# Gated-MLP spatial mixing during the key and value projection: use of PSUM bank 0 and its place in the VectorE and TensorE slot order

A Trainium2 kernel in raw Bass, reviewed for correctness before it was run.

## The reference

~~~python
import jax
import jax.numpy as jnp
from jax import lax
import numpy as np
D_MODEL = 1024
BATCH = 1
SEQ = 128
DEPTH = 2
DEC_BATCH = 1
DEC_SEQ = 1024
PAST_LEN = 128
GRID_W = 64
HEAD_DIM = 64
ATT_HEADS = 8
ATT_KV_HEADS = 2
ATT_GROUP = ATT_HEADS // ATT_KV_HEADS
ATT_WIDTH = ATT_HEADS * HEAD_DIM
KV_WIDTH = ATT_KV_HEADS * HEAD_DIM
M_HEADS = 4
M_DIM = 64
M_WIDTH = M_HEADS * M_DIM
G_GROUPS = 4
G_WIDTH = D_MODEL - ATT_WIDTH - M_WIDTH
CHUNK = 128
Q_BLOCK = 128
D_FF = 4 * D_MODEL
ROPE_BASE = 10000.0
EPS = 1e-6
DEEPNORM_ALPHA = (2 * DEPTH) ** 0.25
DEEPNORM_BETA = (8 * DEPTH) ** -0.25
PROJ_SIZES = (ATT_WIDTH, KV_WIDTH, KV_WIDTH, M_WIDTH, M_WIDTH, M_WIDTH, M_WIDTH, 4 * M_HEADS, G_WIDTH, G_WIDTH)
PROJ_WIDTH = ATT_WIDTH + 2 * KV_WIDTH + 4 * M_WIDTH + 4 * M_HEADS + 2 * G_WIDTH
kernel_name = "hybrid_diffusion_prefix_step"
def layer_norm(x, g, b):
    xf = x.astype(jnp.float32)
    mu = jnp.mean(xf, axis=-1, keepdims=True)
    var = jnp.mean(jnp.square(xf - mu), axis=-1, keepdims=True)
    y = (xf - mu) * lax.rsqrt(var + EPS) * g.astype(jnp.float32) + b.astype(jnp.float32)
    return y.astype(x.dtype)
def rms_norm(x, g):
    xf = x.astype(jnp.float32)
    y = xf * lax.rsqrt(jnp.mean(jnp.square(xf), axis=-1, keepdims=True) + EPS) * g.astype(jnp.float32)
    return y.astype(x.dtype)
def rope_1d(x, ang):
    cos = jnp.cos(ang)[None, :, None, :]
    sin = jnp.sin(ang)[None, :, None, :]
    xa, xb = jnp.split(x.astype(jnp.float32), 2, axis=-1)
    return jnp.concatenate([xa * cos - xb * sin, xa * sin + xb * cos], axis=-1).astype(x.dtype)
def axial_rope(x, rows):
    r, cidx = jnp.meshgrid(jnp.arange(rows, dtype=jnp.float32), jnp.arange(GRID_W, dtype=jnp.float32), indexing='ij')
    n_freq = HEAD_DIM // 4
    inv = ROPE_BASE ** (-jnp.arange(n_freq, dtype=jnp.float32) / n_freq)
    ang_r = r.reshape(-1)[:, None] * inv[None, :]
    ang_c = cidx.reshape(-1)[:, None] * inv[None, :]
    half = HEAD_DIM // 2
    return jnp.concatenate([rope_1d(x[..., :half], ang_r), rope_1d(x[..., half:], ang_c)], axis=-1)
def blocked_attention(q, k, v):
    B, T = q.shape[0], q.shape[1]
    nb = T // Q_BLOCK
    qb = q.reshape(B, nb, Q_BLOCK, ATT_KV_HEADS, ATT_GROUP, HEAD_DIM).transpose(1, 0, 2, 3, 4, 5)
    scale = HEAD_DIM ** -0.5
    def one_block(qblk):
        s = jnp.einsum('bqkgd,bskd->bkgqs', qblk, k).astype(jnp.float32) * scale
        p = jax.nn.softmax(s, axis=-1).astype(v.dtype)
        return jnp.einsum('bkgqs,bskd->bqkgd', p, v)
    o = lax.map(one_block, qb)
    return o.transpose(1, 0, 2, 3, 4, 5).reshape(B, T, ATT_WIDTH)
def mlstm_scan(q, k, v, ig, lf, state):
    B, T, H, D = q.shape
    nc = T // CHUNK
    to_c = lambda a: a.reshape(B, nc, CHUNK, H, D).transpose(1, 0, 3, 2, 4)
    to_cg = lambda a: a.reshape(B, nc, CHUNK, H).transpose(1, 0, 3, 2)
    mask = jnp.tril(jnp.ones((CHUNK, CHUNK), dtype=bool))
    def step(carry, inp):
        C, n, m = carry
        qc, kc, vc, ic, fc = inp
        b = jnp.cumsum(fc, axis=-1)
        logw = jnp.where(mask, b[..., :, None] - b[..., None, :] + ic[..., None, :], -jnp.inf)
        m_t = jnp.maximum(b + m[..., None], jnp.max(logw, axis=-1))
        w = jnp.exp(logw - m_t[..., None])
        s = jnp.einsum('bhtd,bhsd->bhts', qc, kc) * w
        inter = jnp.exp(b + m[..., None] - m_t)
        num = jnp.einsum('bhts,bhse->bhte', s, vc) + inter[..., None] * jnp.einsum('bhtd,bhde->bhte', qc, C)
        den = jnp.sum(s, axis=-1) + inter * jnp.einsum('bhtd,bhd->bht', qc, n)
        h = num / jnp.maximum(jnp.abs(den), jnp.exp(-m_t))[..., None]
        m_new = m_t[..., -1]
        decay = jnp.exp(b[..., -1] + m - m_new)
        wk = jnp.exp(b[..., -1:] - b + ic - m_new[..., None])
        C_new = decay[..., None, None] * C + jnp.einsum('bhs,bhsd,bhse->bhde', wk, kc, vc)
        n_new = decay[..., None] * n + jnp.einsum('bhs,bhsd->bhd', wk, kc)
        return (C_new, n_new, m_new), h
    state = tuple(s.astype(jnp.float32) for s in state)
    final, hs = lax.scan(step, state, (to_c(q), to_c(k), to_c(v), to_cg(ig), to_cg(lf)))
    return hs.transpose(1, 0, 3, 2, 4).reshape(B, T, H, D), final
def mlstm_bidir(q, k, v, o_pre, gates, state_f, state_b):
    B, T = q.shape[0], q.shape[1]
    flip = lambda a: jnp.flip(a, axis=1)
    h_f, st_f = mlstm_scan(q, k, v, gates[:, :, 0], jax.nn.log_sigmoid(gates[:, :, 1]), state_f)
    h_b, st_b = mlstm_scan(flip(q), flip(k), flip(v), flip(gates[:, :, 2]),
                           flip(jax.nn.log_sigmoid(gates[:, :, 3])), state_b)
    h = (h_f + flip(h_b)).reshape(B, T, M_WIDTH)
    return jax.nn.sigmoid(o_pre.astype(jnp.float32)) * h, st_f, st_b
def gmlp_spatial(u, v, ln_g, ln_b, ws, bs):
    B, T, _ = v.shape
    vn = layer_norm(v, ln_g, ln_b)
    vr = vn.reshape(B, T // CHUNK, CHUNK, G_GROUPS, G_WIDTH // G_GROUPS)
    s = jnp.einsum('gts,bcsgd->bctgd', ws, vr) + bs.T[None, None, :, :, None]
    return u * s.reshape(B, T, G_WIDTH)
def modulation(cv, w_mod, b_mod):
    return (jax.nn.silu(cv) @ w_mod + b_mod)[:, None, :]
def trunk_layer(x, mod, p, ctx=None):
    (w_in, q_g, k_g, gate_b, gln_g, gln_b, g_ws, g_bs, w_out, ln1_g, ln1_b, w_ff1, w_ff2, ln2_g, ln2_b) = p
    sh1, sc1, g1, sh2, sc2, g2 = jnp.split(mod, 6, axis=-1)
    B, T, _ = x.shape
    h = x * (1 + sc1) + sh1
    z = h @ w_in
    splits = np.cumsum(PROJ_SIZES)[:-1].tolist()
    qa, ka, va, qm, km, vm, om, gm, ug, vg = jnp.split(z, splits, axis=-1)
    qa = rms_norm(qa.reshape(B, T, ATT_HEADS, HEAD_DIM), q_g)
    ka = rms_norm(ka.reshape(B, T, ATT_KV_HEADS, HEAD_DIM), k_g)
    va = va.reshape(B, T, ATT_KV_HEADS, HEAD_DIM)
    qm = qm.reshape(B, T, M_HEADS, M_DIM).astype(jnp.float32)
    km = km.reshape(B, T, M_HEADS, M_DIM).astype(jnp.float32) * (M_DIM ** -0.5)
    vm = vm.reshape(B, T, M_HEADS, M_DIM).astype(jnp.float32)
    gates = gm.reshape(B, T, 4, M_HEADS).astype(jnp.float32) + gate_b.astype(jnp.float32)
    if ctx is None:
        q_att, k_all, v_all = qa, ka, va
        zero = (jnp.zeros((B, M_HEADS, M_DIM, M_DIM), jnp.float32),
                jnp.zeros((B, M_HEADS, M_DIM), jnp.float32),
                jnp.zeros((B, M_HEADS), jnp.float32))
        st_f, st_b = zero, zero
    else:
        k_c, v_c, st_f, st_b = ctx
        rows = T // GRID_W
        q_att = axial_rope(qa, rows)
        k_all = jnp.concatenate([k_c.astype(x.dtype), axial_rope(ka, rows)], axis=1)
        v_all = jnp.concatenate([v_c.astype(x.dtype), va], axis=1)
    att = blocked_attention(q_att, k_all, v_all)
    m_out, st_f_new, st_b_new = mlstm_bidir(qm, km, vm, om, gates, st_f, st_b)
    g_out = gmlp_spatial(ug, vg, gln_g, gln_b, g_ws, g_bs)
    y = jnp.concatenate([att, m_out.astype(x.dtype), g_out], axis=-1) @ w_out
    x = layer_norm(DEEPNORM_ALPHA * x + g1 * y, ln1_g, ln1_b)
    h2 = x * (1 + sc2) + sh2
    f = jnp.square(jax.nn.relu(h2 @ w_ff1)) @ w_ff2
    x = layer_norm(DEEPNORM_ALPHA * x + g2 * f, ln2_g, ln2_b)
    if ctx is None:
        return x, (ka, va, st_f_new, st_b_new)
    return x, None
def setup_inputs(seed: int = 0) -> dict:
    key = jax.random.key(seed)
    ks = jax.random.split(key, 32)
    nrm = lambda k, shape, s: jax.random.normal(k, shape, jnp.float32) * s
    D = D_MODEL
    gate_off = jnp.array([0.0, 3.0, 0.0, 3.0], jnp.float32)[None, :, None]
    return {
        "x_prompt": nrm(ks[0], (BATCH, SEQ, D), 1.0),
        "x_sample": nrm(ks[1], (DEC_BATCH, DEC_SEQ, D), 1.0),
        "c": nrm(ks[2], (DEC_BATCH, D), 1.0),
        "cache_attn_k": nrm(ks[3], (DEC_BATCH, DEPTH, PAST_LEN, ATT_KV_HEADS, HEAD_DIM), 1.0),
        "cache_attn_v": nrm(ks[4], (DEC_BATCH, DEPTH, PAST_LEN, ATT_KV_HEADS, HEAD_DIM), 1.0),
        "state_mlstm_C": nrm(ks[5], (DEC_BATCH, DEPTH, 2, M_HEADS, M_DIM, M_DIM), 0.1),
        "state_mlstm_n": nrm(ks[6], (DEC_BATCH, DEPTH, 2, M_HEADS, M_DIM), 0.1),
        "state_mlstm_m": nrm(ks[7], (DEC_BATCH, DEPTH, 2, M_HEADS), 0.5),
        "c_ctx": nrm(ks[8], (D,), 1.0),
        "w_mod": nrm(ks[9], (DEPTH, D, 6 * D), 0.5 * D ** -0.5),
        "b_mod": nrm(ks[10], (DEPTH, 6 * D), 0.1),
        "w_in": nrm(ks[11], (DEPTH, D, PROJ_WIDTH), D ** -0.5),
        "q_norm_g": 1.0 + nrm(ks[12], (DEPTH, HEAD_DIM), 0.1),
        "k_norm_g": 1.0 + nrm(ks[13], (DEPTH, HEAD_DIM), 0.1),
        "mlstm_gate_b": gate_off + nrm(ks[14], (DEPTH, 4, M_HEADS), 0.3),
        "gmlp_ln_g": 1.0 + nrm(ks[15], (DEPTH, G_WIDTH), 0.1),
        "gmlp_ln_b": nrm(ks[16], (DEPTH, G_WIDTH), 0.02),
        "gmlp_ws": nrm(ks[17], (DEPTH, G_GROUPS, CHUNK, CHUNK), CHUNK ** -0.5),
        "gmlp_bs": 1.0 + nrm(ks[18], (DEPTH, G_GROUPS, CHUNK), 0.1),
        "w_out": nrm(ks[19], (DEPTH, D, D), DEEPNORM_BETA * D ** -0.5),
        "ln1_g": 1.0 + nrm(ks[20], (DEPTH, D), 0.1),
        "ln1_b": nrm(ks[21], (DEPTH, D), 0.02),
        "w_ff1": nrm(ks[22], (DEPTH, D, D_FF), D ** -0.5),
        "w_ff2": nrm(ks[23], (DEPTH, D_FF, D), DEEPNORM_BETA * D_FF ** -0.5),
        "ln2_g": 1.0 + nrm(ks[24], (DEPTH, D), 0.1),
        "ln2_b": nrm(ks[25], (DEPTH, D), 0.02),
    }
def reference(x_prompt, x_sample, c, cache_attn_k, cache_attn_v, state_mlstm_C, state_mlstm_n, state_mlstm_m,
              c_ctx, w_mod, b_mod, w_in, q_norm_g, k_norm_g, mlstm_gate_b, gmlp_ln_g, gmlp_ln_b, gmlp_ws, gmlp_bs,
              w_out, ln1_g, ln1_b, w_ff1, w_ff2, ln2_g, ln2_b):
    xp, xs = x_prompt, x_sample
    ks_, vs_, Cs_, ns_, ms_ = [], [], [], [], []
    for l in range(DEPTH):
        p = (w_in[l], q_norm_g[l], k_norm_g[l], mlstm_gate_b[l], gmlp_ln_g[l], gmlp_ln_b[l], gmlp_ws[l],
             gmlp_bs[l], w_out[l], ln1_g[l], ln1_b[l], w_ff1[l], w_ff2[l], ln2_g[l], ln2_b[l])
        mod_ctx = modulation(c_ctx[None, :], w_mod[l], b_mod[l])
        xp, (k_l, v_l, sf, sb) = trunk_layer(xp, mod_ctx, p)
        ks_.append(k_l)
        vs_.append(v_l)
        Cs_.append(jnp.stack([sf[0], sb[0]], axis=1))
        ns_.append(jnp.stack([sf[1], sb[1]], axis=1))
        ms_.append(jnp.stack([sf[2], sb[2]], axis=1))
        mod_lat = modulation(c, w_mod[l], b_mod[l])
        ctx = (cache_attn_k[:, l], cache_attn_v[:, l],
               (state_mlstm_C[:, l, 0], state_mlstm_n[:, l, 0], state_mlstm_m[:, l, 0]),
               (state_mlstm_C[:, l, 1], state_mlstm_n[:, l, 1], state_mlstm_m[:, l, 1]))
        xs, _ = trunk_layer(xs, mod_lat, p, ctx)
    new_attn_k = jnp.stack(ks_, axis=1)
    new_attn_v = jnp.stack(vs_, axis=1)
    new_mlstm_C = jnp.stack(Cs_, axis=1)
    new_mlstm_n = jnp.stack(ns_, axis=1)
    new_mlstm_m = jnp.stack(ms_, axis=1)
    return (xp, xs, new_attn_k, new_attn_v, new_mlstm_C, new_mlstm_n, new_mlstm_m)
_drawn_inputs = setup_inputs
def setup_inputs(seed=0):
    import zlib
    import numpy as np
    out = dict(_drawn_inputs(seed))
    spreads = {}
    factors = {'cache_attn_k': 8.0,
     'cache_attn_v': 8.0,
     'state_mlstm_C': 8.0,
     'state_mlstm_n': 8.0,
     'state_mlstm_m': 8.0,
     'q_norm_g': 8.0,
     'gmlp_ln_g': 3.964,
     'gmlp_ln_b': 8.0,
     'gmlp_bs': 4.636}
    for name, (base, spread) in spreads.items():
        noise = np.random.default_rng([zlib.crc32(name.encode()), seed]).standard_normal(out[name].shape)
        drawn = base * np.exp(spread * noise) if base else spread * noise
        out[name] = jnp.asarray(drawn.astype(out[name].dtype))
    for name, factor in factors.items():
        out[name] = (out[name] * factor).astype(out[name].dtype)
    return out
~~~

## The kernel before

This version failed with a data race:

~~~text
PsumBankConflict: PSUM bank conflict (core 0): PE WRITE(ps) and the earlier DVE READ(ps) both use PSUM bank 0, partitions 0-31, and nothing orders them: the earlier instruction is DVE instruction #296 and engine PE is only synchronized with DVE instructions through #295. Two engines may not access one 2048-byte PSUM bank within the same 32-partition quadrant at the same time, reads included and whether or not their bytes overlap (here partitions 0-127 on DVE and 0-127 on PE): the bank is one single-ported RAM per partition and the hardware does not arbitrate. On trn2 the NEFF runs to completion and NRT reports TRAINIUM_NC_ERROR_TYPE_PSUM_COLLISION (NRT_EXEC_COMPLETED_WITH_ERR, code 1004), a colliding read can return corrupted data and a colliding Activation or DVE write is mostly dropped; measured for every pairing of a PE write, an Activation read or write and a DVE read or write in one block, clean across quadrants and across banks. Order the two with a semaphore wait, or put them on different banks. (neuron-cc's scheduler fences such pairs, in a pass concourse does not run; Tile serializes the accesses to each PSUM bank.)
Prior Instruction I-6720 : DVE TensorTensor wait:S[gm_ps]>=1 out=[dt.float32@hh_96_set+256:[[512, 128], [1, 256]]] in=[dt.float32@ps_set:[[4096, 128], [1, 256]], dt.float32@bst_105_set:[[4, 128], [1, 4], [0, 64]]] op=AluOpType.add 
[cut]
~~~

Parts that the change does not touch are left out, as marked.

~~~python
from contextlib import ExitStack
import numpy as np
import concourse.bass as bass
from concourse import mybir
ALU = mybir.AluOpType
ACT = mybir.ActivationFunctionType
AX = mybir.AxisListType
F32 = mybir.dt.float32
F32R = mybir.dt.float32r
P = 128
D = 1024
KT = D // P
SEQ = 128
DEC_SEQ = 1024
NS = DEC_SEQ // P
NT = NS + 1
TOK = NT * P
GRP = 3 * P
NL = 2
HD = 64
HQ, HKV = 8, 2
HG = HQ // HKV
MH = 4
FF = 4 * D
HC = 4 * P
NFF = FF // HC
W = 512
EPS = 1e-6
M_SCALE = HD ** -0.5
ALPHA = (2 * NL) ** 0.25
NEG = -1e30
ZQM, ZKM, ZVM, ZOM, ZUG = 0, 256, 512, 768, 1024
ZW = 1280
ZQ, ZK, ZV = 0, 0, 128
SLOTS = 8
G_IN, G_OUT, G_FF = 5, 2, 2 * NFF
GROUPS = G_IN + G_OUT + G_FF
RAW = 4
ROWS = 36
VE = HD + 1
PV = 2 * VE
NG = 2 * NT
N_E = 2 * (NS * NT + 1)
SCORES_AT = {1: 1, 3: 2, 6: 3}
PREP = ((0, 1), (), (2,), ())
PASSES = 6
FREED = (1, 1, 2, 2, 6, 6, 6, 5, 5)
N_P = 2 * NS * PASSES + 2
N_A = 2 * NS * 3
START = 8
NSLOT = 11
NCH = 4
CHUNKS = NL * 3 * NCH
HALVES = ((0, 1, 2, 3), (6, 7, 8, 9), (4, 5, 10, 11))
Z_CHUNKS = {0: (0, 1, 2), 1: (3, 4), 2: (5, 6, 7)}
M_ROWS = 3 * NCH
TURNED_CHUNKS = range(G_IN + G_OUT + 2, G_IN + G_OUT + 2 + 3 * NCH, 2)
FF_CHUNKS = 2
# ... lines 59 to 75 left out
RING = ring_order()
AT = {e: i for i, e in enumerate(RING)}
C_ID, C_MF, C_MB, C_BM, C_SEL, C_SELP = 0, 128, 256, 384, 514, 514 + 8
NCONST = C_SELP + 4 * 128
# ... lines 80 to 89 left out
FIRST_ORDER = ((0, 0), (1, 0), (0, 1), (1, 1), (0, 2), (1, 2)) + tuple((m, g) for m in (2, 3) for g in range(3))
# ... lines 91 to 125 left out
def build(nc, x_in, cond, w_mod, m_slots, b_mod, b_cols, w_slots, consts, rope, cache_k, cache_v, state0, row_in,
          qk_g, gln, ws_t, bs_t, ln_gb, ln_cols, y_out, k_out, v_out, c_out, n_out, m_out):
    zq_dram = nc.dram_tensor("zq_dram", (NT, P, W), F32, kind="Internal").ap()
    zk_dram = nc.dram_tensor("zk_dram", (NT, P, 2 * P), F32, kind="Internal").ap()
    sc_dram = nc.dram_tensor("sc_dram", (D * 2,), F32, kind="Internal").ap()
    gate_dram = nc.dram_tensor("gate_dram", (NL, 2, 2, 2, W), F32, kind="Internal").ap()
    with ExitStack() as ctx:
# ... lines 133 to 208 left out
        hh = put("hh", [2, MH, HD])
        stg = put("stg", [2, W])
        selc = put("selc", [2 * MH])
        selr = put("selr", [2 * MH], F32R)
        mrow = put("mrow", [5, NT], rows=ROWS)
        dec = put("dec", [8, 2, 2])
        den = put("den", [2, 2, MH])
        wst = put("wst", [4, P])
        glnb = put("glnb", [2, 256])
        bst = put("bst", [4])
# ... lines 219 to 287 left out
        ps = ctx.enter_context(nc.psum_tensor("ps", [P, 8, 512], F32))
        def sem(name):
            return ctx.enter_context(nc.semaphore(name))
        names = """passed const_ld mk_done mod_b_ld mod_b0_ld mod_st mod_ready silu_e mod_ps mod_row mod_tp mod_col phase_end
# ... lines 292 to 295 left out
            u_v u_kw u_ps u_done m_st m_tp m_qk m_D m_S m_w m_sw m_num m_og m_fin st_out
            sp_out0 sp_out1 kva_ld kvb_ld zq_ld zq_rest gm_ld gm_vn gm_ps gm_done k_ones
            at_ld v_st m_read kd_done kd_ps k_hi k_lo kv_out
            qd_done q_ps q_hi_done q_lo_done s_ps mx_done dg_done st_ps ex_done sum_done pv_done mb_ps mb_done
# ... lines 300 to 302 left out
        S = dict((n, sem(n)) for n in names)
# ... lines 304 to 307 left out
        X_BANKS = ((3, 4), (5, 7))
        N_BANKS = ((0, 1), (2, 6))
        T_BANKS = ((4, 5), (6, 7))
        G_BANK, FIRST_BANK = (2, 5), (0, 3)
# ... lines 312 to 437 left out
        def _(pool):
# ... lines 439 to 470 left out
            for L in range(NL):
# ... lines 472 to 483 left out
                pool.dma_start(selp[:], consts[:, C_SELP:C_SELP + 4 * P].rearrange("p (a b) -> p a b", b=P)).then_inc(S["ml_ld"], 16)
                pool.dma_start(wst[:], ws_t[L]).then_inc(S["gm_ld"], 16)
                pool.dma_start(bst[:], bs_t[L]).then_inc(S["gm_ld"], 16)
                pool.dma_start(glnb[:], gln[L]).then_inc(S["gm_ld"], 16)
# ... lines 488 to 510 left out
                for t in range(NT):
                    pool.wait_ge(S["kv_in"], NT * L + t + 1)
                    power(ss[:, t, HQ:HQ + HKV + 1]).then_inc(S["kv_rs"], 1)
                    pool.wait_ge(S["gm_vn"], NT * L + t + 1)
                    spill(t, stg[:, t % 2, 0:2 * P], zk_dram[t])
                    if t == 3:
                        pool.wait_ge(S["cs_ready"], L + 1)
# ... lines 518 to 521 left out
                    if t == NS:
                        pool.dma_start(k_out[L], stg[:, t % 2, 0:P]).then_inc(S["kv_out"], 16)
                        pool.dma_start(v_out[L], stg[:, t % 2, P:2 * P]).then_inc(S["kv_out"], 16)
                for t in range(NT):
                    pool.wait_ge(S["z_done"], START + 45 * L + 36 + t + 1)
                    if t == 1:
                        pool.wait_ge(S["sp_out0"], 16 * (NT * L + 5))
                        pool.wait_ge(S["sp_out1"], 16 * (NT * L + 4))
                    spill(NT + t, stg[:, (NT + t) % 2], zq_dram[t])
                    pool.wait_ge(S["q_in"], NT * L + t + 1)
                    power(ss[:, t, 0:HQ]).then_inc(S["q_rs"], 1)
# ... lines 533 to 573 left out
                def step(t, g, nk, pk, nn, prep):
                    G, E, B, A = counts(L, t, g)
# ... lines 576 to 641 left out
        def _(act):
# ... lines 643 to 687 left out
            def turned_m(L, n):
                N = NT * L + n
# ... lines 690 to 696 left out
            def weights(L, n, d):
                N = NT * L + n
# ... lines 699 to 710 left out
            for L in range(NL):
# ... lines 712 to 782 left out
                for s_ in range(2 * NT):
# ... lines 784 to 794 left out
                    bank = 1 if s_ < NT or not t else t % 2
                    z_tile(L, 3 + s_ // NT, t, stg[:, s_ % 2], ps[:, bank, :])
                    weights(L, s_ // 2, s_ % 2)
                def values_in():
# ... lines 799 to 829 left out
                def step(t, g, nk, pk, nn, prep):
                    G, E, B, A = counts(L, t, g)
# ... lines 832 to 924 left out
        def _(dve):
# ... lines 926 to 1000 left out
            for L in range(NL):
# ... lines 1002 to 1041 left out
                N = DEC_SEQ
# ... lines 1043 to 1113 left out
                def keys_in(t):
                    st = stg[:, t % 2]
                    dve.wait_ge(S["z_done"], START + 45 * L + 27 + t + 1)
                    dve.bn_stats(st6[:, t, 0], st[:, 2 * P:W])
# ... lines 1118 to 1121 left out
                    dve.drain()
                    k2 = ss[:, t, HQ:HQ + HKV]
                    dve.tensor_scalar(k2, k2, 1.0 / HD, EPS, ALU.mult, ALU.add)
                    dve.tensor_scalar(ss[:, t, 10:11], mv[:, t, 1:2], EPS, None, ALU.add).then_inc(S["kv_in"], 1)
                def keys_normed(t):
                    k, v = stg[:, t % 2, 0:P].rearrange("p (a b) -> p a b", b=HD), stg[:, t % 2, 2 * P:W]
                    if t == 0:
                        dve.wait_ge(S["gm_ld"], 64 * L + 64)
                    dve.wait_ge(S["kv_rs"], NT * L + t + 1)
                    dve.scalar_tensor_tensor(v, v, mv[:, t, 0:1], glnb[:, 0], ALU.subtract, ALU.mult)
                    dve.tensor_tensor(k, k, b2(ss[:, t, HQ:HQ + HKV], HD), ALU.mult)
                    dve.drain()
                    dve.scalar_tensor_tensor(v, v, ss[:, t, 10:11], glnb[:, 1], ALU.mult, ALU.add)
                    dve.tensor_tensor(k, k, spread(gk[:], HKV), ALU.mult).then_inc(S["gm_vn"], 1)
                states(NS, 10, 10)
                keys_in(0)
                dve.wait_ge(S["cs_ld"], 16 * L + 16)
                dve.wait_ge(S["ml_zero"], 3 * L + 3)
                dve.drain()
                tmp = hn[:].rearrange("p a b c -> p (a b c)")[:, 0:4 * VE].rearrange("p (a b) -> p a b", b=VE)
                flat = lambda ap: ap.rearrange("p a b c -> p (a b) c")
                for i in range(NS):
                    if i == 2:
                        keys_normed(0)
                    dve.tensor_tensor(tmp, flat(cs[:, i]), b2(dec[:, i].rearrange("p a b -> p (a b)"), VE), ALU.mult)
                    dve.drain()
                    ins = dve.tensor_tensor(flat(cs[:, i + 1]), flat(cs[:, i + 1]), tmp, ALU.add)
                    dve.drain()
                ins.then_inc(S["cs_ready"], 1)
                def keys_turned(t0, t1):
                    m_ = t1 - t0
                    k = z[:, t0:t1, 0:P].rearrange("p a (b c) -> p a b c", c=HD)
                    for v in range(HKV):
                        for r in range(2):
                            h_ = slice(r * HD // 2, (r + 1) * HD // 2)
                            k4, d4, s4 = (ap[:, :, h_].rearrange("p a (b c) -> p a b c", b=2)
                                          for ap in (k[:, :, v], ktmp[:, 0:m_, v], z[:, t0:t1, W + HD:W + 2 * HD]))
                            dve.tensor_tensor(d4, k4[:, :, ::-1, :], s4, ALU.mult)
                    dve.drain()
                    dve.tensor_tensor(k, k, z[:, t0:t1, W:W + HD].unsqueeze(2).broadcast_to([P, m_, HKV, HD]), ALU.mult)
                    dve.drain()
                    dve.tensor_tensor(k, k, ktmp[:, 0:m_], ALU.add).then_inc(S["kd_done"], 1)
                    dve.drain()
                def weighted(n):
                    N = NT * L + n
                    wt_ = wts[n % 2]
                    dve.wait_ge(S["m_S"], START + N + 1)
                    dve.wait_ge(S["m_w"], START + 2 * N + 2)
                    for d in range(2):
                        ins = dve.tensor_tensor(wt_[:, d].rearrange("p a b -> p (a b)"), ps[:, 2, :],
                                                wt_[:, d].rearrange("p a b -> p (a b)"), ALU.mult)
                    ins.then_inc(S["m_sw"], 1)
                def output_gate(n):
                    og_ = ogs[n % 2]
                    dve.wait_ge(S["m_og"], NT * L + n + 1)
                    dve.tensor_scalar(og_[:], og_[:], 1.0, None, ALU.add)
                    dve.drain()
                    dve.reciprocal(og_[:], og_[:])
                def numbers_read(n):
                    N = NT * L + n
                    dve.wait_ge(S["m_num"], START + N + 1)
                    v = lambda b: ps[:, b, 0:2 * PV].rearrange("p (a b) -> p a b", b=VE)
                    pairs = ps[:, 6:8, 0:2 * PV].rearrange("p e (d a b) -> p d a e b", d=2, b=VE)
                    for d in range(2):
                        dve.tensor_tensor(hn[:, d].rearrange("p (a e) b -> p a e b", e=2), pairs[:, d],
                                          b2(cols[:, n, 2, d].rearrange("p (a e) -> p a e", e=2), VE), ALU.mult)
                    dve.drain()
                    for d in range(2):
                        ins = dve.tensor_tensor(hn[:, d], hn[:, d], v(4 + d), ALU.add)
                    return ins
                def outputs_m(n):
                    if n < NS:
                        numbers_read(n)
                    dve.drain()
                    dve.scalar_tensor_tensor(den[:, 0], hn[:, :, :, HD], -1.0, hn[:, :, :, HD], ALU.mult, ALU.max)
                    dve.drain()
                    dve.tensor_tensor(den[:, 0], den[:, 0], cols[:, n, 3], ALU.max)
                    dve.drain()
                    dve.reciprocal(den[:, 1], den[:, 0])
                    dve.drain()
                    for d in range(2):
                        dve.tensor_tensor(hh[:, d], hn[:, d, :, 0:HD], b2(den[:, 1, d], HD), ALU.mult)
                    dve.drain()
                    dve.tensor_tensor(hh[:, 0], hh[:, 0], hh[:, 1], ALU.add)
                    dve.drain()
                    dve.tensor_tensor(z[:, n, ZOM:ZOM + 256], hh[:, 0].rearrange("p a b -> p (a b)"), ogs[n % 2][:],
                                      ALU.mult).then_inc(S["m_fin"], 1)
                def gated(t):
                    ug, gs = z[:, t, ZUG:ZUG + 256], hf_[:, 256:512]
                    dve.wait_ge(S["gm_ps"], NT * L + t + 1)
                    o = t % 2 * 256
                    dve.tensor_tensor(gs.rearrange("p (a b) -> p a b", b=HD), ps[:, 0, o:o + 256].rearrange("p (a b) -> p a b", b=HD),
                                      b2(bst[:], HD), ALU.add)
                    dve.drain()
                    dve.tensor_tensor(ug, ug, gs, ALU.mult).then_inc(S["gm_done"], 1)
                    dve.drain()
                def queries_in(t):
                    st = stg[:, (NT + t) % 2]
                    dve.wait_ge(S["z_done"], START + 45 * L + 36 + t + 1)
                    dve.tensor_tensor(hf_, st, st, ALU.mult)
                    dve.drain()
                    dve.tensor_reduce(ss[:, t, 0:HQ], hf_.rearrange("p (a b) -> p a b", b=HD), AX.X, ALU.add)
                    dve.drain()
                    q8 = ss[:, t, 0:HQ]
                    dve.tensor_scalar(q8, q8, 1.0 / HD, EPS, ALU.mult, ALU.add).then_inc(S["q_in"], 1)
                for s_ in range(2 * NT):
                    n = s_ // 2
                    if s_ == NT - 1:
                        split_lo(dve, L, 4, range(RAW, SLOTS))
                    if 0 < s_ < NT:
                        keys_in(s_)
                    elif s_:
                        queries_in(s_ - NT)
                    if s_ == 0:
                        weighted(0)
                    if s_ % 2 == 0 and n:
                        outputs_m(n - 1)
                    dve.drain()
                    if s_ == 14:
                        dve.wait_ge(S["kva_ld"], 48 * (L + 1))
                        keys_turned(0, 5)
                    if s_ == 16:
                        dve.wait_ge(S["kvb_ld"], 32 * (L + 1))
                        keys_turned(5, NS)
                    if 0 < s_ < NT:
                        keys_normed(s_)
                    if 0 < s_ <= NT:
                        gated(s_ - 1)
                    if s_ % 2:
                        if n:
                            weighted(n)
                        if s_ == NT - 2:
                            split_lo(dve, L, 4, range(RAW))
                        if n < NS:
                            output_gate(n)
                def normed(t, nh, c0, k0, which, extra):
                    o_ = qn[:, 0:nh * HD].rearrange("p (a b) -> p a b", b=HD)
                    dve.tensor_tensor(o_, zq[:, t, c0:c0 + nh * HD].rearrange("p (a b) -> p a b", b=HD),
                                      b2(ss[:, t, k0:k0 + nh], HD), ALU.mult)
                    dve.drain()
                    dve.scalar_tensor_tensor(o_, o_, extra, spread(gq[:, which], nh), ALU.mult, ALU.mult)
                    dve.drain()
                def rotated(t, nh, a):
                    o_ = qn[:, 0:nh * HD].rearrange("p (a b) -> p a b", b=HD)
                    dve.tensor_tensor(qd[:, a:a + nh, 0], o_, spread(rope_of(t, 0), nh), ALU.mult)
                    for r in range(2):
                        h_ = HD // 2
                        q4 = o_[:, :, r * h_:(r + 1) * h_].rearrange("p a (b c) -> p a b c", b=2)
                        d4 = qd[:, a:a + nh, 1, r * h_:(r + 1) * h_].rearrange("p a (b c) -> p a b c", b=2)
                        s4 = rope_of(t, 1)[:, r * h_:(r + 1) * h_].rearrange("p (b c) -> p b c", b=2)
                        dve.tensor_tensor(d4, q4[:, :, ::-1, :], spread(s4, nh), ALU.mult)
                def doubled(nh, a):
                    dve.drain()
                    dve.tensor_tensor(qd[:, a:a + nh, 0], qd[:, a:a + nh, 0], qd[:, a:a + nh, 1], ALU.add)
                    dve.drain()
                    return dve.tensor_copy(qd[:, a:a + nh, 1], qd[:, a:a + nh, 0])
                def keys_lo(n):
                    c = slice(n * P, (n + 1) * P)
                    dve.wait_ge(S["k_hi"], 10 * L + n + 1)
                    low_rows = slice(0, HD) if key_rows(n).start else slice(HD, P)
                    dve.tensor_tensor(kst[low_rows, :, c], ps[0:HD, n % 4, 0:2 * P].rearrange("p (a b) -> p a b", b=P),
                                      kst2[0:HD, :, c].bitcast(F32), ALU.subtract).then_inc(S["k_lo"], 1)
                for n in range(2):
                    keys_lo(n)
                dve.wait_ge(S["at_ld"], 48 * L + 48)
                def queries(t, g, parts=range(3)):
                    o = g * HG
                    sample = not (isinstance(t, int) and t == NS)
                    if 0 in parts:
                        normed(t, HG, ZQ + o * HD, o, 0, HD ** -0.5)
                    if 1 in parts and sample:
                        rotated(t, HG, o)
                    if 2 in parts and sample:
                        doubled(HG, o).then_inc(S["qd_done"], 1)
                    elif 2 in parts:
                        dve.tensor_copy(qd[:, o:o + HG], qn[:, 0:HG * HD].rearrange("p (a b) -> p a b", b=HD).unsqueeze(2)
                                        .broadcast_to([P, HG, 2, HD])).then_inc(S["qd_done"], 1)
                def queries_lo(G, g):
                    dve.wait_ge(S["q_hi_done"], G + 1)
                    dve.tensor_tensor(q_lo[0:HD, g], ps[0:HD, 7, :].rearrange("p (a b) -> p a b", b=P),
                                      q_hi[0:HD, g].bitcast(F32), ALU.subtract).then_inc(S["q_lo_done"], 1)
                def maximum(G, g, h, nk, bank=0):
                    dve.wait_ge(S["s_ps"], START + HG * G + h + 1)
                    i_ = ps[:, bank:bank + 3, :].rearrange("p a b -> p (a b)")[:, 0:NT * P].unsqueeze(1) if nk == NT else ps[:, 0:1, 0:P]
                    dve.tensor_reduce(nm[:, g, h:h + 1], i_, AX.XY, ALU.max, negate=True).then_inc(S["mx_done"], 1)
                def maxima(G, g):
                    dve.wait_ge(S["s_ps"], START + HG * (G + 1))
                    dve.tensor_reduce(nm[:, g], ps[:, 0, :].rearrange("p (a b) -> p a b", b=P), AX.X, ALU.max,
                                      negate=True).then_inc(S["mx_done"], HG)
                def outputs(t, g, G):
                    dve.wait_ge(S["ot_ps"], START + G + 1)
                    o4 = ps[:, 7, :].rearrange("p (a b) -> p a b", b=P)
                    o3 = zq[:, t, g * 256:g * 256 + 256].rearrange("p (a b) -> p a b", b=HD)
                    s4 = ps[:, 6, :].rearrange("p (a b c) -> p a b c", b=4, c=32)[:, :, :, 0]
                    dve.tensor_reduce(rinv[:, 0], s4, AX.X, ALU.add)
                    dve.drain()
                    dve.reciprocal(rinv[:, 0], rinv[:, 0])
                    dve.tensor_copy(o3, o4[:, :, HD:P])
                    dve.drain()
                    dve.tensor_tensor(o3, o3, o4[:, :, 0:HD], ALU.add)
                    dve.drain()
                    dve.tensor_tensor(o3, o3, b2(rinv[:, 0], HD), ALU.mult).then_inc(S["oy_done"], 1)
                def outputs_last(G):
                    dve.wait_ge(S["ot_ps"], START + G + 1)
                    for g in range(2):
                        dve.reciprocal(rinv[:, g], ps[:, 6, :].rearrange("p (a b) -> p a b", b=P)[:, :, 32 * g])
                    dve.drain()
                    for g in range(2):
                        o3 = zq[:, NS, g * 256:g * 256 + 256].rearrange("p (a b) -> p a b", b=HD)
                        o4 = ps[:, 7, :].rearrange("p (a b) -> p a b", b=P)[:, :, g * HD:(g + 1) * HD]
                        ins = dve.tensor_tensor(o3, o4, b2(rinv[:, g], HD), ALU.mult)
                    ins.then_inc(S["oy_done"], 2)
                def step(t, g, nk, pk, nn, prep):
                    G, E, B, A = counts(L, t, g)
                    if nn:
                        queries_lo(G + 1, 1 - g)
                    dve.drain()
                    for h in range(HG if nn > 1 else 0):
# ... lines 1340 to 1558 left out
        def _(pe):
# ... lines 1560 to 1605 left out
            for L in range(NL):
# ... lines 1607 to 1610 left out
                        pe.wait_ge(S["mod_col"], NCH)
                    if t > 1:
                        pe.wait_ge(S["hi_done"], t - 1)
                    for k in range(KT):
                        mm = pe.transpose(ps[:, T_BANKS[t % 2][k // 4], (k % 4) * P:(k % 4 + 1) * P], acc[:, t, k * P:(k + 1) * P], ident[:])
                    mm.then_inc(S["xT_ps"], 1)
                def gates_row(t):
                    pe.wait_ge(S["gt_done"], NT * L + t + 1)
                    if t % 3 == 0 and t:
                        pe.wait_ge(S["gr_done"], 3 * L + t // 3)
                    pe.transpose(ps[:, G_BANK[L], t % 3 * P:(t % 3 + 1) * P], gt[:, t % 3], ident[:]).then_inc(S["gt_tp"], 1)
                if not L:
                    for t in range(2):
                        first_turned(t)
                else:
                    pe.wait_ge(S["f_acc"], START + 18 * NFF * L)
                def first_modulation(t):
                    i, at = t // 2, t % 2 * 4
                    if i and not at:
                        pe.wait_ge(S["mod_col"], NCH + i)
                    if i < 3:
                        mod_slots(NCH + i, range(at, at + 4), 3)
                def modulation(c, t):
                    here = Z_CHUNKS.get(c, ()) if L == 0 else ()
                    if not here or t == 0 or c == 0:
                        return
                    n, w_ = (2, 4) if len(here) == 3 else (3, 3)
                    i, at = (t - 1) // n, (t - 1) % n * w_
                    if i < len(here):
                        mod_slots(NCH + here[i], range(at, min(at + w_, KT)), 3)
                    if 0 < i <= len(here) and at == 0 and kind_of(NCH + here[i - 1]) < 2:
                        mod_turn(NCH + here[i - 1], 2)
                def rows_T():
                    pe.wait_ge(S["act_row"], 2 * L + 2)
                    own(pe)
                    for t in range(NT):
                        for q, r in enumerate((ri, rf, r_r, r_d)):
                            o = (t % 3) * 4 * ROWS + q * ROWS
                            pe.transpose(ps[:, 4 + t // 3, o:o + ROWS], r[:, t * P:(t + 1) * P], ident[0:ROWS, 0:ROWS])
                    pe.wait_ge(S["ml_ld"], 32 * L + 32)
                    for j in range(4):
                        mm = pe.matmul(ps[:, 7, j * NT:(j + 1) * NT], selp[0:ROWS, j], mrow[:, 4], start=True, stop=True)
                    mm.then_inc(S["rt_ps"], 1)
                def states(n):
                    pe.wait_ge(S["u_v"], NT * L + n + 1)
                    pe.wait_ge(S["u_kw"], NT * L + n + 1)
                    pe.wait_ge(S["u_done"], START + NT * L + n - 1)
                    if n == 0:
                        pe.wait_ge(S["row_free"], L + 1)
                    for d in range(2):
                        for p_ in range(2):
                            mm = pe.matmul(ps[:, 4 + 2 * (n % 2) + d, p_ * PV:(p_ + 1) * PV], kws[n % 2][:, d, p_ * P:(p_ + 1) * P],
                                           vexts[n % 2][:, 2 * p_:2 * p_ + 2, :].rearrange("p a b -> p (a b)"), start=True, stop=True)
                    mm.then_inc(S["u_ps"], 1)
                def turned_m(n):
                    pe.wait_ge(S["m_sw"], START + NT * L + n)
                    for p_ in range(2):
                        pe.transpose(ps[:, 2, p_ * P:(p_ + 1) * P], z[:, n, ZQM + p_ * P:ZQM + (p_ + 1) * P], ident[:])
                        mm = pe.transpose(ps[:, 2, (2 + p_) * P:(3 + p_) * P], z[:, n, ZKM + p_ * P:ZKM + (p_ + 1) * P], ident[:])
                    mm.then_inc(S["m_tp"], 1)
                def decay_m(n, d):
                    pe.wait_ge(S["m_w"], START + 2 * (NT * L + n) + d)
                    pe.matmul(ps[:, 3, :], idr[:], mkr[:, d].unsqueeze(1).broadcast_to([P, MH, P]), start=True, stop=False)
                    for h in range(MH):
                        mm = pe.matmul(ps[:, 3, h * P:(h + 1) * P], selr[0:64 + ROWS, d * MH + h:d * MH + h + 1].broadcast_to([64 + ROWS, P]),
                                       rneg[:, n * P:(n + 1) * P],
                                       start=False, stop=(h == MH - 1))
                    mm.then_inc(S["m_D"], 1)
                def scores_m(n):
                    pe.wait_ge(S["m_qk"], START + NT * L + n + 1)
                    for p_ in range(2):
                        mm = pe.matmul(ps[:, 2, p_ * 256:(p_ + 1) * 256], kT[:, p_],
                                       qbd[:, p_].rearrange("p a b -> p (a b)"), start=True, stop=True)
                    mm.then_inc(S["m_S"], 1)
                def numerators_m(n):
                    pe.wait_ge(S["m_fin"], START + NT * L + n)
                    pe.wait_ge(S["cs_ready"], L + 1)
                    for d, s_ in enumerate((n, NS - 1 - n) if n < NS else (NT, NT)):
                        for p_ in range(2):
                            for e in range(2):
                                a, o = slice(HD * e, HD * e + HD), (2 * d + p_) * VE
                                pe.matmul(ps[:, 6 + e, o:o + VE], qbd[a, p_, e], cs[a, s_, d, p_], start=True, stop=True)
                    pe.wait_ge(S["m_sw"], START + NT * L + n + 1)
                    pe.wait_ge(S["m_st"], NT * L + n + 1)
                    for d in range(2):
                        for h in range(MH):
                            mm = pe.matmul(ps[:, 4 + d, h * VE:(h + 1) * VE], wts[n % 2][:, d, h], vexts[n % 2][:, h], start=True, stop=True)
                    mm.then_inc(S["m_num"], 1)
                def gmlp(t):
                    pe.wait_ge(S["gm_vn"], NT * L + t + 1)
                    if t > 1:
                        pe.wait_ge(S["gm_done"], NT * L + t - 1)
                    o = t % 2 * 256
                    for g in range(4):
                        mm = pe.matmul(ps[:, 0, o + g * HD:o + (g + 1) * HD], wst[:, g], stg[:, t % 2, 2 * P + g * HD:2 * P + (g + 1) * HD],
                                       start=True, stop=True)
                    mm.then_inc(S["gm_ps"], 1)
                for c in range(G_IN):
                    for t in range(NT):
                        x = 9 * c + t
                        s_ = x - 27
                        bank = x % 2 if s_ < 0 else 1 if s_ < NT or not t else t % 2
                        if not (L or c) and t + 2 < NT:
                            first_turned(t + 2)
                        if not c:
                            bank = FIRST_BANK[L] + t % 2
                            pe.wait_ge(S["h_done"], START + 2 * NT * L + t + 1)
                        pe.wait_ge(S["z_done"], START + 45 * L + x - (1 if s_ < 1 or s_ > NT + 2 else 0))
                        if s_ == NT + 2:
                            pe.wait_ge(S["gm_done"], NT * (L + 1))
                        dense(L, c, t, bank, W if c else 256 + 4 * MH, t == 0, t == NT - 1, S["z_ps"])
                        if 1 <= x <= NT:
                            gates_row(x - 1)
                        if not (L or c):
                            if t in (2, 4, 6):
                                mod_turn(NCH + t // 2 - 1, 3, GRP)
                            if t < 6:
                                first_modulation(t)
                        modulation(c, t)
                        if c == 1 and t == 6:
                            rows_T()
                        if c == 2 and t:
                            states(t - 1)
                        if s_ == 0:
                            states(NS)
                        if s_ >= 2 and s_ % 2 == 0:
                            numerators_m(s_ // 2 - 1)
                        if s_ >= 0 and s_ % 2 == 0:
                            turned_m(s_ // 2)
                        if s_ > 0 and s_ % 2:
                            scores_m(s_ // 2)
                        if 1 <= s_ <= NT:
                            gmlp(s_ - 1)
                        if s_ >= 0:
                            decay_m(s_ // 2, s_ % 2)
                def keys_T(n):
                    src = keys_of(n) if n < NS else kvt[:, 0] if n == NS else keys_of(NS)
                    if n == NS:
                        pe.wait_ge(S["at_ld"], 48 * L + 48)
                    pe.wait_ge(S["k_lo"], START + 10 * L + n - 3)
                    for v in range(HKV):
                        mm = pe.transpose(ps[0:HD, n % 4, v * P:(v + 1) * P], src[:, v * HD:(v + 1) * HD], ident[:])
                    mm.then_inc(S["kd_ps"], 1)
                pe.wait_ge(S["kd_done"], 2 * (L + 1))
                pe.wait_ge(S["z_done"], START + 45 * (L + 1))
                own(pe)
                for n in range(2):
                    keys_T(n)
                numerators_m(NS)
                def busy(n, bank):
                    for _ in range(n):
                        pe.matmul(ps[HD:P, bank, 256:256 + P], ident[:, 0:HD], ident[:], start=True, stop=True)
                for n in range(2, 6):
                    keys_T(n)
                def queries_T(G, g):
                    pe.wait_ge(S["qd_done"], G + 1)
                    pe.wait_ge(S["oy_done"], START + G - 2)
                    for h in range(HG):
                        mm = pe.transpose(ps[:, 7, h * P:(h + 1) * P], qd[:, g * HG + h].rearrange("p a b -> p (a b)"), ident[:])
                    mm.then_inc(S["q_ps"], 1)
                def scores(G, g, h, nk, pk, bank=0):
                    pe.wait_ge(S["mx_done"], START + HG * G + h - (1 if bank or not pk and G % NG == 0 else 0))
                    if h == 0:
                        pe.wait_ge(S["q_hi_done"], G + 1)
                    tiles = kst[:, g, 0:NS * P].rearrange("p (a b c) -> p a b c", b=2, c=P)
                    for b in range(2):
                        a = key_rows(b)
                        pe.matmul(ps[:, bank + b, :], q_hi[a, g, h], tiles[a, :, b], start=True, stop=True)
                    a = key_rows(NS)
                    pe.matmul(ps[:, bank + 2, 0:P], q_hi[a, g, h], kst[a, g, NS * P:NT * P], start=True, stop=True).then_inc(S["s_ps"], 1)
                def scores_last(G, g):
                    pe.wait_ge(S["mx_done"], START + HG * G)
                    pe.wait_ge(S["q_hi_done"], G + 1)
                    for h in range(HG):
                        mm = pe.matmul(ps[:, 0, h * P:(h + 1) * P], q_hi[:, g, h], kst[:, g, NT * P:(NT + 1) * P], start=True, stop=True)
                    mm.then_inc(S["s_ps"], HG)
                def scores_T(G, E, g, j, nk, pk):
                    if j == 0:
                        pe.wait_ge(S["q_lo_done"], START + G + 1)
                        pe.wait_ge(S["mb_done"], G + 1)
                    pe.wait_ge(S["ex_done"], START + E + j - 1)
                    k2 = slice((j if nk == NT else NT) * P, (j + 1 if nk == NT else NT + 1) * P)
                    out = ps[:, 3 + (j + g) % 2, :]
                    pe.matmul(out, kst[:, g, k2], q_hi[:, g].rearrange("p a b -> p (a b)"), start=True, stop=False)
                    pe.matmul(out, kst2[:, g, k2], q_lo[:, g].rearrange("p a b -> p (a b)"), start=False, stop=True).then_inc(S["st_ps"], 1)
# ... lines 1796 to 1837 left out
                def step(t, g, nk, pk, nn, prep):
                    G, E, B, A = counts(L, t, g)
# ... lines 1840 to 1976 left out
_INS = ["x_in", "cond", "w_mod", "m_slots", "b_mod", "b_cols", "w_slots", "consts", "rope", "cache_k", "cache_v", "state0", "row_in",
        "qk_g", "gln", "ws_t", "bs_t", "ln_gb", "ln_cols"]
_OUTS = [(NT, P, D), (NL, P, P), (NL, P, P), (NL, 2, MH, HD, HD), (NL, 2, MH, HD, 1), (NL, 2, MH, 1)]
# ... lines 1980 to 2044 left out
def program(nc, arrays):
    args = [nc.dram_tensor(f"in_{n}", v.shape, F32, kind="ExternalInput").ap() for n, v in arrays.items()]
    args += [nc.dram_tensor(f"out_{i}", s, F32, kind="ExternalOutput").ap() for i, s in enumerate(_OUTS)]
# ... lines 2048 to 2060 left out
~~~

## The change

The spatial matmuls of the gated MLP write 256 columns of PSUM bank 0, and VectorE adds the bias and multiplies the result into the `ug` part of `z`. The change drops the two half-bank buffers, so every token tile uses columns 0 to 255, and `gmlp(t)` starts only after `gated(t - 1)` has finished with the bank. To keep TensorE from waiting long, `gated(s_ - 1)` moves to the front of the VectorE slot, ahead of `outputs_m`, `keys_normed` and `weighted`.

~~~diff
--- before.py
+++ after.py
@@ -1208,10 +1208,9 @@
                                       ALU.mult).then_inc(S["m_fin"], 1)
                 def gated(t):
                     ug, gs = z[:, t, ZUG:ZUG + 256], hf_[:, 256:512]
                     dve.wait_ge(S["gm_ps"], NT * L + t + 1)
-                    o = t % 2 * 256
-                    dve.tensor_tensor(gs.rearrange("p (a b) -> p a b", b=HD), ps[:, 0, o:o + 256].rearrange("p (a b) -> p a b", b=HD),
+                    dve.tensor_tensor(gs.rearrange("p (a b) -> p a b", b=HD), ps[:, 0, 0:256].rearrange("p (a b) -> p a b", b=HD),
                                       b2(bst[:], HD), ALU.add)
                     dve.drain()
                     dve.tensor_tensor(ug, ug, gs, ALU.mult).then_inc(S["gm_done"], 1)
                     dve.drain()
@@ -1231,8 +1230,10 @@
                     if 0 < s_ < NT:
                         keys_in(s_)
                     elif s_:
                         queries_in(s_ - NT)
+                    if 0 < s_ <= NT:
+                        gated(s_ - 1)
                     if s_ == 0:
                         weighted(0)
                     if s_ % 2 == 0 and n:
                         outputs_m(n - 1)
@@ -1244,10 +1245,8 @@
                         dve.wait_ge(S["kvb_ld"], 32 * (L + 1))
                         keys_turned(5, NS)
                     if 0 < s_ < NT:
                         keys_normed(s_)
-                    if 0 < s_ <= NT:
-                        gated(s_ - 1)
                     if s_ % 2:
                         if n:
                             weighted(n)
                         if s_ == NT - 2:
@@ -1697,13 +1696,11 @@
                             mm = pe.matmul(ps[:, 4 + d, h * VE:(h + 1) * VE], wts[n % 2][:, d, h], vexts[n % 2][:, h], start=True, stop=True)
                     mm.then_inc(S["m_num"], 1)
                 def gmlp(t):
                     pe.wait_ge(S["gm_vn"], NT * L + t + 1)
-                    if t > 1:
-                        pe.wait_ge(S["gm_done"], NT * L + t - 1)
-                    o = t % 2 * 256
+                    pe.wait_ge(S["gm_done"], NT * L + t)
                     for g in range(4):
-                        mm = pe.matmul(ps[:, 0, o + g * HD:o + (g + 1) * HD], wst[:, g], stg[:, t % 2, 2 * P + g * HD:2 * P + (g + 1) * HD],
+                        mm = pe.matmul(ps[:, 0, g * HD:(g + 1) * HD], wst[:, g], stg[:, t % 2, 2 * P + g * HD:2 * P + (g + 1) * HD],
                                        start=True, stop=True)
                     mm.then_inc(S["gm_ps"], 1)
                 for c in range(G_IN):
                     for t in range(NT):
~~~

## The check

The check is the build for the chip, then a run in the instruction-level simulator with its race detector on. The run must end, and the outputs must be finite and agree with the reference within bounds. The ways it can end:

A. it passes
B. a data race: two accesses to the same memory (SBUF, PSUM or DRAM) that nothing orders, a PSUM bank conflict among them
C. a semaphore race: a wait that different increments can meet, or an increment or clear that is not ordered with a wait and can change what the wait sees
D. deadlock or hang: instructions wait on each other for ever, whether the build finds the cycle, the simulator stops, or the run times out
E. NaN or inf turns up in an output or on the way
F. wrong values: finite, but they differ from the reference by more than the check allows
G. a read of memory that was never written or still holds another tile's data, or an access out of bounds
H. the build refuses the kernel: no space, an operand or instruction that the hardware rules do not allow, or a check of the builder such as low-precision accumulation
I. the chip stops the program with an error

## The review, before the run

**Bank 0, matmul against read.** The Trainium skill's "PSUM — Partial Sum Buffer" says that two engines may not touch one bank in one quadrant at once, even in disjoint columns, so separate halves gave no protection.
- `gmlp(t)` now waits `gm_done >= NT * L + t`. That count is reached by the multiply of `gated(t - 1)`, which follows the PSUM read and a `drain()`.
- For t = 1 in layer 0, the reported case, the wait is for 1, and only `gated(0)` supplies it.
- For t = 0 in layer 1 the wait is for 9, met by `gated(8)` of layer 0.
- `gated(t)` waits `gm_ps >= NT * L + t + 1`, and there is one increment per `gmlp`.
- VectorE alone increments `gm_done` in the code shown, nine times per layer.

**Bank 0, other users.**
- Projection tile x = 26 is the last to use bank 0 before `gmlp(0)` at x = 28. Slot 28 first waits `z_done` for START + 45L + 28, so tile 26 has been evacuated.
- Tiles s_ = 0 to 10 use bank 1. The first return to bank 0 is s_ = 11, behind `gm_done >= NT * (L + 1)`.
- ScalarE computes the same bank with `1 if s_ < NT or not t else t % 2`.

**Deadlock from the move.** `gated(s_ - 1)` waits for TensorE slot s_ as far as `gmlp`, so nothing there may need later work from VectorE slot s_.
- Even slot 2n: `numerators_m(n - 1)` needs `outputs_m(n - 2)` (VectorE slot 2n - 2) and `weighted(n - 1)` (slot 2n - 1). `turned_m(n)` needs `weighted(n - 1)`.
- Odd slot: `scores_m(n)` needs `m_qk` from ScalarE.
- `gmlp(s_ - 1)` needs `keys_normed(s_ - 1)` and `gated(s_ - 2)`, both in VectorE slot s_ - 1.
- Slot 0 calls no `gated`. `weighted(0)` needs TensorE slot 1, whose `gmlp(0)` needs `keys_normed(0)`, already done in the state recurrence, and in layer 1 also `gated(8)` of layer 0.
- In slot 9, `queries_in(0)` precedes `gated(8)` as before.

No cycle appears. `keys_normed(t)` now follows `gated(t - 1)`, so `gm_vn` already implies the new wait.

**Orderings weakened by the move.** `gm_done` for tile s_ - 1 no longer implies `outputs_m` or `keys_normed` of the same slot. The visible waiters do not need that: `gmlp(t)` sits behind all of VectorE slot t - 1, and the slot 11 wait refers to slot 9, which has neither call.

**Scratch.** The tool message places `gs` at `hh + 256`, so `hf_` is a view of `hh`, which `outputs_m` also writes.
- `gated` ends with a drain before `outputs_m` writes `hh`.
- A drain follows `outputs_m` before the next slot reuses `hh`.
- `queries_in` drains after its reduction reads `hf_`, and the visible drain in `keys_in` falls after its omitted lines.

**Staging.** `gmlp(t)` reads `stg[:, t % 2]`. ScalarE overwrites it for tile t + 2, whose `z_ps` comes after `gmlp(t)` in TensorE order. The spill DMAs are untouched.

**Neighbouring banks.** Bank 2 is handed over by `m_qk`, `m_S` and `m_sw`, bank 3 by `m_w`, and banks 4 to 7 by `m_fin` and `cs_ready`. Bank 1 waits for the previous tile through s_ = 10; s_ = 12 waits for tile 10. All of this is unchanged.

**Values.** Write and read both use columns 0:256. Each group of 64 columns is one `start=True, stop=True` matmul, and all 256 are written before the read. The arithmetic is unchanged.

**Least trust.** The omitted ScalarE slot body (`turned_m`, `weights` and the waits before `z_tile`) could hide a dependence on VectorE order. Also, the earlier version stopped at the first `gated`, so code after that point has not been shown to be clean in this form.

Chances: A 81%, B 8%, C 1%, D 4%, E 1%, F 3%, G 1%, H 1%, I 0%.
Forecast: A

## The result

The version passed the check. It also gave the right result on a Trainium2 chip.

## Why

**What the earlier failure fixes.** The DVE access named there waits `S[gm_ps]>=1` and reads 256 columns from the start of `ps`. That is the bias add of `gated(0)` in layer 0.

The next TensorE write to bank 0 after `gmlp(0)` is `gmlp(1)`, since projection tiles use bank 1 from s_ = 0 to s_ = 10. In that version `gmlp(1)` skipped the wait under `if t > 1` and waited only for `gm_vn`. `keys_normed(1)` supplied that count, and it stood directly before `gated(0)` in VectorE order. This agrees with the message that PE was synchronized through #295 while the read was #296. For t > 1 the old wait `NT * L + t - 1` covered only `gated(t - 2)`. By the lines printed, even t had the same gap. For odd t from 3 on, `numerators_m` earlier in the same TensorE slot waits `m_sw` from `weighted`, which stood after `gated(t - 1)` in VectorE order, so that pair was ordered. No run of that version reached those trips.

Different halves did not help. The tool message says the rule holds "whether or not their bytes overlap".

**What orders the bank now.** Two separate chains do so.
- `pe.wait_ge(S["gm_done"], NT * L + t)` needs `gated(t - 1)`. Its `gm_done` increment is on the multiply, which follows the PSUM read and a `dve.drain()`. For t = 0 of layer 1 the wait is for 9, the count left by layer 0.
- `gated(s_ - 1)` now stands before `keys_normed(s_)`. So `gm_vn >= NT * L + t + 1` already lies behind the bank read of `gated(t - 1)`.

By the code, either chain would close the reported pair. Neither was tried without the other, so that is not run. The reverse direction is unchanged: `gated(t)` waits `gm_ps` for `NT * L + t + 1`, with one increment per `gmlp`.

**Why one 256-column buffer is safe.** `gmlp(t)` and `gated(t)` both use columns 0:256. The next write comes only after the read. Had one side kept `o = t % 2 * 256`, odd tiles would have been read from columns that the matching matmuls did not write (not run).

**Why it does not deadlock.** In VectorE slot s_, `gated(s_ - 1)` waits for `gmlp(s_ - 1)`, which is in TensorE slot s_. That matmul needs `gated(s_ - 2)` and `keys_normed(s_ - 1)`, both in earlier VectorE code. Before it in an even slot 2n, `numerators_m(n - 1)` needs `outputs_m(n - 2)` and `weighted(n - 1)`, which are also in earlier slots.

At the start, `weighted(0)` in VectorE slot 0 needs `decay_m(0, 1)` in TensorE slot 1, behind `gmlp(0)`. From VectorE, `gmlp(0)` needs `keys_normed(0)`, which ran in the state recurrence before slot 0, and in layer 1 also `gated(8)` of layer 0.

A wait of `NT * L + t + 1` would have made `gmlp(t)` wait for `gated(t)`, which waits for `gmlp(t)` (not run).

**Scratch.** The tool message places the output `gs` at offset 256 of `hh`. `outputs_m` writes `hh` too and now comes after `gated`, whose last line is a drain. A drain also follows `outputs_m` in the slot.

**The hand-back of bank 0.** Projection tiles return to bank 0 at s_ = 11, behind `pe.wait_ge(S["gm_done"], NT * (L + 1))`, which covers `gated(8)` of s_ = 9.

**Not settled.** The ScalarE slot body is partly left out, so its waits rest on the passing run rather than on lines read. The runs do not show whether moving `gated` saved time.

## On a chip

The chip run gave the right result, so nothing about this run is left open on values; a simulator pass alone would have left the real timing of the engines untested. The Trainium skill's "PSUM — Partial Sum Buffer" says a collision is not arbitrated and can return wrong data, so what protects later runs is the order in the code, namely the `gm_done`, `gm_vn` and `gm_ps` waits, and not one clean execution.

## The review in hindsight

The forecast was right. The deciding step was to take bank 0 as one resource for TensorE and VectorE, and then to match counts: "`gmlp(t)` now waits `gm_done >= NT * L + t`", reached by `gated(t - 1)` after the read and a drain. The second deciding step was the slot-by-slot deadlock trace, including the odd start where `weighted(0)` needs TensorE slot 1.

One weakness is of placement. The remark "`gm_vn` already implies the new wait" closes the deadlock paragraph, although it is a second, independent proof that the bank is ordered and belonged with the bank argument. The review also said that the halves gave no protection without working out which later trips had the same gap as the reported pair: by the lines printed, those with even t from 2 on, and t = 1 of layer 1.

The place it trusted least, the ScalarE slot body, is partly left out above, and the run showed no fault there.

## What to carry to other kernels

Two halves of one PSUM bank are not a double buffer between TensorE and VectorE: the bank and the 32-partition quadrant are what must be handed over. When a buffer goes from two halves to one, check that the producer's wait moved from the consumer of two trips ago to the consumer of the last trip, on both the first trip and the first trip of the next layer. When a consumer is moved earlier in its engine's stream, list what the other engine must do before it is satisfied, and check that none of that needs code now placed after it. Check too the scratch it shares with the calls it has passed.
